# A change to a kernel

A Trainium2 kernel in Tile for eight cores. Each change is traced through the code before it is run; then its result is given, and at the end why.

## The inputs

From the reference program:

~~~python
D_MODEL = 1024
BATCH = 1
SEQ = 1024
DEPTH = 2
CHUNK = 64
Q_BLOCK = 128
N_MEM = 256
EPS = 1e-6
DA_HEADS = 4
DA_DIM = 64
DA_VDIM = 2 * DA_DIM
SB_HEADS = 4
SB_DIM = 64
MLA_HEADS = 4
MLA_NOPE = 64
MLA_ROPE = 32
MLA_V = 64
MLA_Q_RANK = 256
MLA_KV_RANK = 128
ROPE_THETA = 10000.0
NUM_BUCKETS = 32
MAX_DISTANCE = 128
MEM_HEADS = 4
MEM_DIM = 64
D_FF = 4 * D_MODEL
MIX_WIDTH = DA_HEADS * DA_VDIM + SB_HEADS * SB_DIM + MLA_HEADS * MLA_V
IN_SIZES = (DA_HEADS * 2 * DA_DIM, DA_HEADS * 2 * DA_DIM, DA_HEADS * DA_VDIM,
            SB_HEADS * SB_DIM, SB_HEADS * SB_DIM, SB_HEADS * SB_DIM,
            MLA_Q_RANK, MLA_KV_RANK, MLA_ROPE)
IN_COLS = sum(IN_SIZES)
kernel_name = "hybrid_chunk_causal_diff_sb_mla_trunk"
~~~

The reference program's inputs, by name, type and shape, before any split over the cores:

~~~text
x: bfloat16 [1, 1024, 1024]
mem: bfloat16 [1, 256, 1024]
rel_bias: bfloat16 [32, 8]
mix_norm_g: bfloat16 [2, 1024]
w_in: bfloat16 [2, 1024, 2720]
da_q_norm_g: bfloat16 [2, 64]
da_k_norm_g: bfloat16 [2, 64]
da_lambda: bfloat16 [2, 4, 64]
da_subln_g: bfloat16 [2, 128]
sb_out_g: bfloat16 [2, 64]
mla_cq_norm_g: bfloat16 [2, 256]
mla_ckv_norm_g: bfloat16 [2, 128]
w_mla_uq: bfloat16 [2, 256, 384]
w_mla_ukv: bfloat16 [2, 128, 512]
mla_q_norm_g: bfloat16 [2, 96]
mla_k_norm_g: bfloat16 [2, 96]
mla_out_g: bfloat16 [2, 64]
w_out: bfloat16 [2, 1024, 1024]
memx_norm_g: bfloat16 [2, 1024]
mem_norm_g: bfloat16 [2, 1024]
w_mem_q: bfloat16 [2, 1024, 256]
w_mem_kv: bfloat16 [2, 1024, 512]
mem_q_norm_g: bfloat16 [2, 64]
mem_k_norm_g: bfloat16 [2, 64]
w_mem_o: bfloat16 [2, 256, 1024]
ffn_norm_g: bfloat16 [2, 1024]
w_ff1: bfloat16 [2, 1024, 4096]
w_ff2: bfloat16 [2, 4096, 1024]
~~~

## The kernel

This version passes the check below. Parts that the changes do not touch are left out, as marked.

~~~python
import math
from contextlib import ExitStack
import ml_dtypes
import numpy as np
import concourse.bass as bass
from concourse import mybir
F = mybir.dt.float32
B = mybir.dt.bfloat16
H = mybir.dt.float16
FR = mybir.dt.float32r
ACT = mybir.ActivationFunctionType
ALU = mybir.AluOpType
AX = mybir.AxisListType.X
ALL = [list(range(8))]
ROWS = ("core_a", "core_b", "hbm")
EPS = 1e-6
NEG = -1.0e9
L = 2
NW = 6
# ... lines 20 to 38 left out
    one = np.ones((128, 128), np.float32)
# ... lines 40 to 60 left out
def kernel(tc, ins, outs):
    nc = tc.nc
    V, S, G, T = nc.vector, nc.scalar, nc.gpsimd, nc.tensor
# ... lines 64 to 68 left out
    with ExitStack() as es:
        C = es.enter_context(tc.tile_pool(name="const", bufs=1))
        WP = es.enter_context(tc.tile_pool(name="wts", bufs=NW))
        W2 = es.enter_context(tc.tile_pool(name="wsm", bufs=1))
        A = es.enter_context(tc.tile_pool(name="act", bufs=1))
        R2 = es.enter_context(tc.tile_pool(name="rot", bufs=2))
        PS = es.enter_context(tc.psum_pool(name="ps", bufs=4))
        PB = es.enter_context(tc.psum_pool(name="pb", bufs=2))
        D = es.enter_context(tc.tile_pool(name="dram", bufs=1, space=bass.MemoryType.DRAM))
        def ps(shape=None, dt=F):
            return PS.tile(shape or [128, 512], dt, name="ps")
        def big():
            return PB.tile([128, 1024], F, name="big")
        S.preload_act_table_set("natural_log_exp_and_others")
        x = C.tile([128, 1024], F, name="x")
        xb = A.tile([128, 1024], B, name="xb", tag="xo")
        nc.sync.dma_start(out=xb[:], in_=ins["x"][0])
        comb = A.tile([128, 11 * 128], B, name="comb", tag="y")
        nc.sync.dma_start(out=comb[:], in_=com_t[:])
        gslot = {}
        def gain_rows(gt, o, at, name, src, n, rep=1):
            if rep == 1:
                G.dma_start(out=gt[at:at + n, :], in_=src)
            else:
                for i in range(rep):
                    G.dma_start(out=gt[at:at + n, 64 * i:64 * i + 64], in_=src)
# ... lines 95 to 101 stand in the diff
        at = gain_rows(growA, 0, at, "cq", ins["mla_cq_norm_g"][:, :].rearrange("l (k p) -> (l k) p", p=128), 4)
        at = gain_rows(growA, 0, at, "ckv", ins["mla_ckv_norm_g"][:, :], 2)
        win0 = ins["w_in"][0].rearrange("(k p) n -> p k n", p=128)
        def load_in_part(win, wi, ids):
            for i in ids:
                wi[i] = wload(win[:, :, i * 512:min(2720, i * 512 + 512)], (8, min(512, 2720 - i * 512)))
        def load_lat(l):
            wuq = W2.tile([128, 2, 384], B, name="wuq")
            nc.sync.dma_start(out=wuq[:], in_=ins["w_mla_uq"][l].rearrange("(k p) n -> p k n", p=128))
# ... lines 111 to 122 stand in the diff
        pid = nc.sync.partition_id()
        half = nc.sync.snap(pid & 1)
        rope = C.tile([128, 33], F, name="rope")
# ... lines 126 to 140 stand in the diff
            o = ro[0]
            ro[0] += w
            S.dma_start(out=rows[:, o:o + w], in_=ins[key][:, :].rearrange("l n -> (l n)").partition_broadcast(128))
            return rowf[:, o:o + w].rearrange("p (l n) -> p l n", l=layers)
        gdq = rows_bc("da_q_norm_g", 64)
# ... lines 146 to 169 stand in the diff
            pg = ps()
            T.transpose(pg[:, 0:n], gf[:], identf[0:n, 0:n])
            V.tensor_copy(out=gcol[:, o:o + n], in_=pg[:, 0:n])
        gain_cols(growA, 32, 0, "om")
        def gc(name, l, n, per=None):
            o = gslot[name] + l * (per or n)
# ... lines 176 to 181 stand in the diff
            S.activation(t[:, 0:w], ss, ACT.Ln, scale=1.0 / n, bias=epsc[:, 0:1])
# ... lines 183 to 192 stand in the diff
            sv = sq[:, 0:gn * dn].rearrange("p (g d) -> p g d", g=gn)
            S.activation(sv, src3, ACT.Square)
            ss = R2.tile([128, 16], F, name="gss")
            V.reduce_sum(out=ss[:, 0:gn], in_=sv, axis=AX)
            r = R2.tile([128, 16], F, name="grs")
            rsq(r[:, 0:gn], ss[:, 0:gn], dn)
            return r
        def bc(r, gn, dn):
            return r[:, 0:gn].unsqueeze(2).to_broadcast([128, gn, dn])
        def transT(src, n, gain, hl=None, base=0, tag="h"):
            hi, lo = hl or (A.tile([128, 8, 128], B, name="hi_" + tag), A.tile([128, 8, 128], B, name="lo_" + tag))
            for c in range(0, n, 4):
                m = min(4, n - c)
                p = ps()
                for i in range(m):
                    T.transpose(p[:, i * 128:i * 128 + 128], src[:, (c + i) * 128:(c + i + 1) * 128], ident)
                pv = p[:, 0:m * 128].rearrange("p (a b) -> p a b", a=m)
                gv = gain[:, c:c + m].unsqueeze(2).to_broadcast([128, m, 128])
                o = slice(base + c, base + c + m)
                V.tensor_tensor(out=hi[:, o], in0=pv, in1=gv, op=ALU.mult)
                hf = R2.tile([128, 4, 128], F, name="hf", tag="gsq")
                for i in range(m):
                    S.activation(hf[:, i], p[:, i * 128:i * 128 + 128], ACT.Copy, scale=gain[:, c + i:c + i + 1])
                V.tensor_tensor(out=lo[:, o], in0=hf[:, 0:m], in1=hi[:, o], op=ALU.subtract)
            return hi, lo
        def mm2(p, hl, nk, w, first=True, last=True, base=0):
            for k0 in range(0, nk, 4):
                for i in range(2):
                    for k in range(k0, min(k0 + 4, nk)):
                        T.matmul(p, hl[i][:, base + k], w(k), start=(first and k == 0 and i == 0), stop=(last and i == 1 and k == nk - 1))
        def split16(src, hi, lo):
            S.copy(out=hi, in_=src)
            V.tensor_tensor(out=lo, in0=src, in1=hi, op=ALU.subtract)
        def alltoall(dst, src, pat="R p S f -> S p R f"):
# ... lines 227 to 233 stand in the diff
                cc.remote_dma_broadcast_einops(dst, src, remote_sem=recv, repeat=pat)
# ... lines 235 to 240 stand in the diff
        V.memset(k2[64:68], 1.0)
        V.memset(q2[64:128], 0.0)
        memK = C.tile([128, 4, 256], F, name="memK")
        memV = C.tile([128, 4, 2, 128], H, name="memV")
        def load_in(l):
            wi = [None] * 6
            win = ins["w_in"][l].rearrange("(k p) n -> p k n", p=128)
            load_in_part(win, wi, (5, 4))
            wl = load_lat(l)
            load_in_part(win, wi, (0, 1, 3, 2))
            return (wi,) + wl
        li = [0.8 - 0.6 * math.exp(-0.3 * l) for l in range(L)]
# ... lines 253 to 255 left out
        def setup_bias():
            relw = relb[:].to_broadcast([32, 128])
            drs = []
            for v in range(2):
                p = ps()
# ... lines 261 to 285 left out
        def memory_kv():
            nkvf = C.tile([128, 1], F, name="nkvf")
            V.tensor_scalar(out=nkvf[:], in0=kvf, scalar1=-1.0, scalar2=1.0, op0=ALU.mult, op1=ALU.add)
            moutk = A.tile([128, 256], F, name="moutk")
            moutv = A.tile([128, 256], H, name="moutv")
            mf2 = A.tile([128, 2, 1024], F, name="mf", tag="t9")
            for t in range(2):
                mf = mf2[:, t]
                G.tensor_copy(out=mf, in_=memb[:, t])
                r = row_rstd(memb[:, t], 1024)
                hl = transT(mf, 8, gc("memn", 0, 8), hl=(A.tile([128, 8, 128], B, name="hi_m", tag="acc"), A.tile([128, 8, 128], B, name="lo_m", tag="qq")))
                p = ps()
                mm2(p[:, 0:128], hl, 8, lambda k: wmk[:, k])
                kv = R2.tile([128, 2, 64], F, name="mkv")
                S.activation(kv[:].rearrange("p a b -> p (a b)"), p[:, 0:128], ACT.Copy, scale=r[:])
                rg = grp_rstd(kv[:], 2, 64)
                kn = R2.tile([128, 2, 64], F, name="mkn")
                V.tensor_tensor(out=kn[:], in0=kv[:], in1=bc(rg, 2, 64), op=ALU.mult)
                V.tensor_tensor(out=kn[:], in0=kn[:], in1=gek[:].to_broadcast([128, 2, 64]), op=ALU.mult)
                V.tensor_scalar(out=kn[:], in0=kn[:], scalar1=kvf, scalar2=None, op0=ALU.mult)
                V.scalar_tensor_tensor(out=kn[:], in0=kv[:], scalar=nkvf[:], in1=kn[:], op0=ALU.mult, op1=ALU.add)
                knw = kn[:].rearrange("p a b -> p (a b)")
                V.tensor_copy(out=moutv[:, t * 128:t * 128 + 128], in_=knw)
# ... lines 309 to 323 stand in the diff
                V.tensor_copy(out=t[:, 4:6], in_=gc("sbo", l, 1).to_broadcast([128, 2]))
                V.tensor_copy(out=t[:, 6:8], in_=gc("mlo", l, 1).to_broadcast([128, 2]))
                gy.append(t)
            V.tensor_scalar(out=gffn[:], in0=gcol[:, gslot["ffn"]:gslot["ffn"] + 16], scalar1=0.125, scalar2=None, op0=ALU.mult)
        comr = C.tile([128, 3 * 128], FR, name="comr")
        G.tensor_copy(out=comr[:], in_=comb[:, 0:384])
        eye4 = C.tile([4, 4, 128], H, name="eye4")
        G.tensor_copy(out=eye4[:].rearrange("p a b -> p (a b)"), in_=comb[0:4, 896:1408])
        identr, trir, onesr = comr[:, 0:128], comr[:, 128:256], comr[:, 256:384]
        tabr = C.tile([128, 768], FR, name="tabr")
        G.tensor_copy(out=tabr[:], in_=tabf0[:, 0:768])
        sel = C.tile([128, 2], F, name="sel")
        V.tensor_copy(out=sel[:], in_=tabf0[:, 768:770])
# ... lines 337 to 346 stand in the diff
            r1 = row_rstd(x[:], 1024)
            r1q = R2.tile([128, 1], F, name="r1q")
            V.tensor_scalar(out=r1q[:], in0=r1[:], scalar1=0.125, scalar2=None, op0=ALU.mult)
            hl = transT(x[:], 8, gc("mix", l, 8))
            stA = A.tile([128, 8, 256], H, name="stA", tag="t4a")
            stS = A.tile([128, 8, 256], H, name="stS", tag="t4b")
            stB = A.tile([96, 8, 256], F, name="stB", tag="t8a")
            stC = A.tile([128, 8, 516], H, name="stC", tag="t8b")
            rB = A.tile([100, 8, 256], F, name="rB", tag="rB")
            rC = A.tile([128, 8, 516], H, name="rC", tag="rC")
            G.memset(rB[96:100, :, 128:256], 1.0)
            if l == 0:
                drs = setup_bias()
            G.memset(stC[:, :, 128:130], 1.0)
            G.memset(stC[:, :, 450:452], 1.0)
            def proj(i):
                n = min(512, 2720 - i * 512)
                p = ps()
                mm2(p[:, 0:n], hl, 8, lambda k: wi[i][:, k])
                return p
            def units16(tg, dst):
                st = R2.tile([128, 8, 128], H, name="hl16")
                split16(tg, st[:, :, 0:64], st[:, :, 64:128])
                pp = PS.tile([128, 8, 128], H, name="ps")
# ... lines 371 to 373 left out
            def unit_dst(st):
                def go(pp, qk):
                    S.copy(out=st[:, 0:4, qk * 128:qk * 128 + 128], in_=pp[:, 0:4])
                    V.tensor_copy(out=st[:, 4:8, qk * 128:qk * 128 + 128], in_=pp[:, 4:8])
                return go
            def normed(p, qk):
                t = R2.tile([128, 8, 64], F, name="pr")
                S.activation(t[:].rearrange("p a b -> p (a b)"), p[:], ACT.Copy, scale=r1[:])
                rg = grp_rstd(t[:], 8, 64)
                tn = R2.tile([128, 8, 64], F, name="prn")
                V.tensor_tensor(out=tn[:], in0=t[:], in1=bc(rg, 8, 64), op=ALU.mult)
                gg = (gdq if qk == 0 else gdk)[:, l].unsqueeze(1).to_broadcast([128, 8, 64])
                V.tensor_tensor(out=tn[:], in0=tn[:], in1=gg, op=ALU.mult)
                return tn
            def values(src, scale, o, w, lo_o):
                vf = R2.tile([128, 4, 128], F, name="vf", tag="sp")[:, :, 0:w]
                if scale is None:
                    S.copy(out=vf, in_=src)
                else:
                    S.activation(vf, src, ACT.Copy, scale=scale)
                ch = stC[:, :, o:o + w].rearrange("p (h m) t -> p h m t", m=2)
                cl = stC[:, :, lo_o:lo_o + w].rearrange("p (h m) t -> p h m t", m=2)
                V.tensor_copy(out=ch[:, :, 0], in_=vf)
# ... lines 397 to 402 stand in the diff
            S.activation(lat[:, 256:416], p5[:, 0:160], ACT.Copy, scale=r1[:])
            S.activation(lat[:, 0:256], p4[:, 256:512], ACT.Copy, scale=r1[:])
            p0 = proj(0)
            latn = A.tile([128, 384], F, name="latn")
            rq = row_rstd(lat[:, 0:256], 256)
            V.tensor_scalar(out=latn[:, 0:256], in0=lat[:, 0:256], scalar1=rq[:], scalar2=None, op0=ALU.mult)
            rk = row_rstd(lat[:, 256:384], 128)
            V.tensor_scalar(out=latn[:, 256:384], in0=lat[:, 256:384], scalar1=rk[:], scalar2=None, op0=ALU.mult)
            gl3 = A.tile([128, 3], F, name="gl3")
            V.tensor_copy(out=gl3[:, 0:2], in_=gc("cq", l, 2))
            V.tensor_copy(out=gl3[:, 2:3], in_=gc("ckv", l, 1))
            values(p4[:, 0:256].rearrange("p (h t) -> p h t", h=4), r1[:], 258, 64, 322)
# ... lines 415 to 417 left out
            pk = ps()
            mm2(pk[:], lh, 1, lambda k: wukv[:, k], base=2)
            pq = ps()
            mm2(pq[:, 0:384], lh, 2, lambda k: wuq[:, k])
            units16(t0[:], lambda pp: unit_dst(stA)(pp, 0))
# ... lines 423 to 439 left out
            t = R2.tile([128, 8, 64], F, name="pr")
# ... lines 441 to 444 left out
            def dst(pp):
                sv = stS[:].rearrange("p (h c) f -> p h c f", c=2)
# ... lines 447 to 453 left out
            for qk in range(2):
                t = mt[qk]
                rg = grp_rstd(t[:], 4, 96)
                tn = R2.tile([128, 4, 96], F, name="mqn", tag="prn")
                V.tensor_tensor(out=tn[:], in0=t[:], in1=bc(rg, 4, 96), op=ALU.mult)
                gg = gmq if qk == 0 else gmk
                V.tensor_tensor(out=tn[:], in0=tn[:], in1=gg[:, l].unsqueeze(1).to_broadcast([128, 4, 96]), op=ALU.mult)
                cosb = rope[:, 0:16].unsqueeze(1).to_broadcast([128, 4, 16])
                sinb = rope[:, 16:32].unsqueeze(1).to_broadcast([128, 4, 16])
                rt = R2.tile([128, 4, 4, 16], F, name="rt", tag="sp")
                x1, x2 = tn[:, :, 64:80], tn[:, :, 80:96]
# ... lines 465 to 469 left out
                V.tensor_tensor(out=x2, in0=rt[:, 2], in1=rt[:, 3], op=ALU.add)
                p2 = ps()
                for h in range(4):
                    T.transpose(p2[0:96, h * 128:h * 128 + 128], tn[:, h], ident)
                sv = stB[:, :, qk * 128:qk * 128 + 128].rearrange("p (h m) t -> p h m t", m=2)
# ... lines 475 to 483 stand in the diff
            wmq = wmem[:, 0:2048].rearrange("p (a b) -> p a b", a=8)
            wmo = wmem[:, 2048:4096].rearrange("p (a b) -> p a b", a=2)
            nc.sync.dma_start(out=wmq, in_=ins["w_mem_q"][l].rearrange("(k p) n -> p k n", p=128))
            nc.sync.dma_start(out=wmo, in_=ins["w_mem_o"][l].rearrange("(k p) n -> p k n", p=128))
            w1v = ins["w_ff1"][l].rearrange("(k p) n -> p k n", p=128)
            w2v = ins["w_ff2"][l].rearrange("(c k p) n -> c p k n", p=128, k=8)
            def load1(c, pool=None, tag=None):
# ... lines 491 to 501 stand in the diff
                n = b + 1
                p = big() if n > 4 else ps()
                for c in range(0, n, 4):
                    m = min(4, n - c)
                    has = max(0, (c + m) - max(c, n - 2))
                    T.matmul(p[:, c * 128:(c + m) * 128], qq[:, b], rDA[:, c:c + m, 128:256], start=True, stop=(has == 0))
# ... lines 508 to 511 left out
                V.reduce_max(out=mxA[:, b:b + 1], in_=p[:, 0:n * 128], axis=AX)
                if b % 4 == 3:
                    pt = ps()
                    T.transpose(pt[0:4, 0:128], mxA[:, b - 3:b + 1], ident)
                    V.tensor_tensor(out=q2[64:68, b - 3:b + 1], in0=pt[0:4, 0:128].unsqueeze(1).to_broadcast([4, 4, 128]), in1=eye4[:], op=ALU.mult)
            qs = A.tile([128, 4, 128], H, name="qs")
            ql = A.tile([64, 4, 128], H, name="ql")
            qt = R2.tile([128, 2, 4, 128], H, name="qt", tag="sp")
            V.tensor_scalar(out=qt[:, 0], in0=rSB[:, 0:8:2, 0:128], scalar1=sel[:, 0:1], scalar2=None, op0=ALU.mult)
            V.scalar_tensor_tensor(out=qt[:, 1], in0=rSB[:, 1:8:2, 0:128], scalar=sel[:, 1:2], in1=qt[:, 0], op0=ALU.mult, op1=ALU.add)
# ... lines 522 to 524 left out
            acc = A.tile([128, 512], FR, name="acc")
            AT = [None] * 4
            ATA = A.tile([128, 20 * 128], H, name="ATA", tag="t8a")
            def sb_pair(p):
# ... lines 529 to 531 left out
                rl_ = ql[:, p:4].rearrange("p a b -> p (a b)")
# ... lines 533 to 537 left out
                zm = R2.tile([128, 2, 512], FR, name="zm", bufs=1)[:, :, 0:n]
                V.tensor_scalar(out=zm, in0=zp, scalar1=0.0, scalar2=None, op0=ALU.max)
                na = R2.tile([128, 2, 512], F, name="na")[:, :, 0:n]
                V.scalar_tensor_tensor(out=na, in0=zm.bitcast(F), scalar=-2.0, in1=zp, op0=ALU.mult, op1=ALU.add)
                S.activation(na, na, ACT.Exp)
                lg = R2.tile([128, 2, 512], FR, name="lg", bufs=1)[:, :, 0:n]
                S.activation(lg, na, ACT.Ln, bias=1.0)
                for src in (zm, lg):
                    for e in range(2):
                        T.matmul(zp[:, e], trir, src[:, e], start=False, stop=False, skip_group_check=True)
                    T.matmul(zp[:, 0], onesr, src[:, 1], start=False, stop=False, skip_group_check=True)
                if p < 3:
                    for e in range(2):
# ... lines 551 to 563 stand in the diff
                AT[p] = a
            ptoff = [sum(8 - u for u in range(t)) for t in range(8)]
            PT = A.tile([128, 36 * 128], H, name="PT", tag="t9")
            def da_exp(c):
                for t in range(4 * c + 4):
                    b0 = max(t, 4 * c)
                    m = 4 * c + 4 - b0
                    p = ps()
                    T.matmul(p[:, 0:m * 128], rDA[:, t, 128:256], qq[:, b0:b0 + m].rearrange("p a b -> p (a b)"), start=True, stop=False)
                    near = [b for b in (t, t + 1) if b0 <= b < b0 + m]
                    T.matmul(p[:, 0:m * 128], k2[:, t], q2[:, b0:b0 + m].rearrange("p a b -> p (a b)"), start=False, stop=(not near))
                    if near:
                        o = (near[0] - t) * 128
                        T.matmul(p[:, (near[0] - b0) * 128:(near[-1] - b0 + 1) * 128], identr, dT[:, o:o + len(near) * 128], start=False, stop=True)
# ... lines 578 to 584 stand in the diff
            r2M = A.tile([128, 8, 64], F, name="r2M", tag="qq")
            def da_pv(b):
                p = ps()
                for t in range(b + 1):
                    o = (ptoff[t] + b - t) * 128
                    T.matmul(p[:, 0:130], PT[:, o:o + 128], rC[:, t, 0:130], start=(t == 0), stop=False)
                    T.matmul(p[:, 0:128], PT[:, o:o + 128], rC[:, t, 130:258], start=False, stop=(t == b))
                ri = R2.tile([128, 1], F, name="ri")
                V.reciprocal(out=ri[:], in_=p[:, 128:129])
                S.activation(stD[:, b], p[:, 0:128], ACT.Copy, scale=ri[:])
            sb_pair(3)
            da_exp(0)
            sb_pair(2)
            da_exp(1)
# ... lines 599 to 604 stand in the diff
            qt2 = R2.tile([96, 4, 128], F, name="qt2", tag="sp")
            V.tensor_scalar(out=qt2[:], in0=rB[0:96, 0:8:2, 0:128], scalar1=sel[0:96, 0:1], scalar2=None, op0=ALU.mult)
            V.scalar_tensor_tensor(out=qm[0:96], in0=rB[0:96, 1:8:2, 0:128], scalar=sel[0:96, 1:2], in1=qt2[:], op0=ALU.mult, op1=ALU.add)
            mxB = A.tile([128, 4], F, name="mxB")
            for j in range(4):
                n = 2 * j + 2
                p = big() if n > 4 else ps()
                for c in range(0, n, 4):
                    m = min(4, n - c)
                    last = c + m == n
                    T.matmul(p[:, c * 128:(c + m) * 128], qm[0:96, j], rB[0:96, c:c + m, 128:256], start=True, stop=not last)
                    if last:
                        T.matmul(p[:, (n - 2) * 128:n * 128], identr, tabr[:, 256:512], start=False, stop=True)
                V.reduce_max(out=mxB[:, j:j + 1], in_=p[:, 0:n * 128], axis=AX)
            pt = ps()
            T.transpose(pt[0:4, 0:128], mxB[:], ident)
            V.tensor_tensor(out=qm[96:100], in0=pt[0:4, 0:128].unsqueeze(1).to_broadcast([4, 4, 128]), in1=eye4[:], op=ALU.mult)
            for j in range(4):
                p = ps()
# ... lines 624 to 632 left out
            MTA = A.tile([128, 20 * 128], H, name="MTA", tag="t8b")
            for t in range(8):
# ... lines 635 to 637 left out
                p = ps()
                T.matmul(p[:, 0:n], rB[0:100, t, 128:256], qm[:, j:4].rearrange("p a b -> p (a b)"), start=True, stop=False)
# ... lines 640 to 642 left out
                S.activation(a, p[:, 0:n], ACT.Exp)
                MT.append(a)
            for j in range(4):
                p = ps()
                for t in range(2 * j + 2):
                    a = MT[t][:, (j - t // 2) * 128:(j - t // 2 + 1) * 128]
                    T.matmul(p[:, 0:66], a, rC[:, t, 386:452], start=(t == 0), stop=False)
                    T.matmul(p[:, 0:64], a, rC[:, t, 452:516], start=False, stop=(t == 2 * j + 1))
                ri = R2.tile([128, 1], F, name="ri")
# ... lines 652 to 659 stand in the diff
            def out_part(k0, nk, first, last):
                transT(y[:, k0 * 128:(k0 + nk) * 128], nk, gy[l][:, k0:k0 + nk], hl=hl, base=k0)
                for hh in range(2):
                    mm2(po[:, hh * 512:hh * 512 + 512], hl, nk, lambda k: wo[(k0 + k) // 4][:, (k0 + k) % 4, hh * 512:hh * 512 + 512],
                        first=first, last=last, base=k0)
            rv = r2D[:].rearrange("p (h m) f -> p h m f", m=2)
            yd = y[:, 0:512].rearrange("p (h f) -> p h f", h=4)
            V.scalar_tensor_tensor(out=yd, in0=rv[:, :, 1], scalar=nlam[l][:], in1=rv[:, :, 0], op0=ALU.mult, op1=ALU.add)
            rg = grp_rstd(yd, 4, 128)
            V.tensor_tensor(out=yd, in0=yd, in1=bc(rg, 4, 128), op=ALU.mult)
            out_part(0, 4, True, False)
            for z, r2 in ((0, r2S), (1, r2M)):
                rv = r2[:].rearrange("p (h m) f -> p h m f", m=2)
                yz = y[:, 512 + 256 * z:768 + 256 * z].rearrange("p (h f) -> p h f", h=4)
                V.tensor_tensor(out=yz, in0=rv[:, :, 0], in1=rv[:, :, 1], op=ALU.add)
                rg = grp_rstd(yz, 4, 64)
                V.tensor_tensor(out=yz, in0=yz, in1=bc(rg, 4, 64), op=ALU.mult)
# ... lines 677 to 740 stand in the diff
            w2s = [load2(0, 0), load2(0, 1), load2(0, 2), load2(0, 3), load2(1, 0, A, "t9"), load2(1, 1, A, "t8a"), load2(1, 2, A, "rB"), load2(1, 3, A, "rC")]
            for c in range(8):
                w1 = w1s[c]
                p = ps()
                for i in range(4):
# ... lines 746 to 748 left out
                rl = R2.tile([128, 512], F, name="rl", tag="sp")
                S.activation(rl[:], p[:], ACT.Relu)
                V.tensor_tensor(out=fv, in0=rl[:], in1=rl[:], op=ALU.mult)
            if l + 1 < L:
                wnext = load_in(l + 1)
            for hh in range(2):
                po = ps()
                for c in range(4):
                    for k in range(8):
                        T.matmul(po[:], fT[:, 8 * c + k], w2s[4 * hh + c][:, k], start=(c == 0 and k == 0), stop=(c == 3 and k == 7))
                cs = slice(hh * 512, hh * 512 + 512)
                if l + 1 < L:
# ... lines 761 to 768 left out
~~~

## The check

Each version is built for the chip and then run in the instruction-level simulator with its race detector on. The run must end, and the outputs must be finite and agree with the reference within bounds. A version can fail by a data race, a semaphore race, a deadlock, NaN or inf, wrong values, a read of memory that it has not written, or a refusal by the build. The simulator fills memory that was never written with NaN and refuses most reads of bytes that still belong to an earlier tile. Tile gives a tile its slot at its first write; tiles of one tag take their slots in the order in which the code first writes them, while other ready work may be reordered; a deadlock over slots is found when the kernel is built.

## Change 1, to the kernel above

~~~diff
--- before.py
+++ after.py
@@ -95,7 +95,7 @@
             gslot[name] = o + at
             return at + n
         growA = A.tile([32, 128], B, name="growA", tag="qs")
-        growB = A.tile([38, 128], B, name="growB", tag="ql")
+        growB = A.tile([40, 128], B, name="growB", tag="ql")
         V.memset(growA[:], 0.0)
         at = gain_rows(growA, 0, 0, "mix", ins["mix_norm_g"][:, :].rearrange("l (k p) -> (l k) p", p=128), 16)
         at = gain_rows(growA, 0, at, "memn", ins["mem_norm_g"][:, :].rearrange("l (k p) -> (l k) p", p=128), 8)
@@ -111,12 +111,20 @@
             wukv = W2.tile([128, 1, 512], B, name="wukv")
             nc.sync.dma_start(out=wukv[:, 0], in_=ins["w_mla_ukv"][l])
             return wuq, wukv
+        def after(ins, other):
+            if other is not None:
+                tc.add_manual_dep(ins.ins, other.name, mybir.DependencyInfo(mybir.DependencyClass.Sync, mybir.DependencyReason.DATA))
+        gate = [None]
         def wload(view, shape, pool=None, tag=None):
             t = (pool or WP).tile([128, 4096], B, name="w", tag=tag or "w")
             n = shape[0] * shape[1]
             v = t[:, 0:n].rearrange("p (a b) -> p a b", a=shape[0])
-            nc.sync.dma_start(out=v, in_=view)
+            after(nc.sync.dma_start(out=v, in_=view), gate[0])
             return v
+        wmk = A.tile([128, 8, 128], B, name="wmk", tag="mq")
+        memb = A.tile([128, 2, 1024], B, name="memb", tag="t8a")
+        nc.sync.dma_start(out=memb[:], in_=ins["mem"][0].rearrange("(t p) d -> p t d", p=128))
+        nc.sync.dma_start(out=wmk[:], in_=ins["w_mem_kv"][0].rearrange("(k p) n -> p k n", p=128))
         wi0 = [None] * 6
         load_in_part(win0, wi0, (5, 4))
         wlat0 = load_lat(0)
@@ -126,15 +134,10 @@
         nc.sync.dma_start(out=rope[:], in_=rope_t[bass.ds(pid * 128, 128), :])
         tabf0 = A.tile([128, 770], B, name="tabf0", tag="pm")
         nc.sync.dma_start(out=tabf0[:], in_=half_t[bass.ds(half, 1), :, :].rearrange("o p f -> p (o f)"))
-        load_in_part(win0, wi0, (0,))
-        wmk = A.tile([128, 8, 128], B, name="wmk", tag="mq")
-        memb = A.tile([128, 2, 1024], B, name="memb", tag="t8a")
-        nc.sync.dma_start(out=memb[:], in_=ins["mem"][0].rearrange("(t p) d -> p t d", p=128))
-        nc.sync.dma_start(out=wmk[:], in_=ins["w_mem_kv"][0].rearrange("(k p) n -> p k n", p=128))
-        load_in_part(win0, wi0, (1, 3, 2))
+        load_in_part(win0, wi0, (0, 1, 3, 2))
         wnext = (wi0,) + wlat0
-        rows = R2.tile([128, 1344], B, name="rows", tag="zm", bufs=1)
-        rowf = C.tile([128, 832], F, name="rowf")
+        rows = R2.tile([128, 1216], B, name="rows", tag="zm", bufs=1)
+        rowf = C.tile([128, 704], F, name="rowf")
         ro = [0]
         def rows_bc(key, n, layers=L):
             w = layers * n
@@ -146,24 +149,24 @@
         gdk = rows_bc("da_k_norm_g", 64)
         gmq = rows_bc("mla_q_norm_g", 96)
         gmk = rows_bc("mla_k_norm_g", 96)
-        geq = rows_bc("mem_q_norm_g", 64)
         gek = rows_bc("mem_k_norm_g", 64, layers=1)
         relb = C.tile([32, 1], B, name="relb")
         S.dma_start(out=relb[:], in_=ins["rel_bias"][:, :])
         ohs = R2.tile([32, 2, 384], B, name="ohs", tag="lg", bufs=1)
         G.dma_start(out=ohs[:], in_=oh_t[:])
-        lm0 = rows[:, 832:1344].rearrange("p (l a b) -> p l a b", l=L, a=4)
-        G.dma_start(out=rows[:, 832:1344], in_=ins["da_lambda"][:, :, :].rearrange("l a b -> (l a b)").partition_broadcast(128))
+        lm0 = rows[:, 704:1216].rearrange("p (l a b) -> p l a b", l=L, a=4)
+        G.dma_start(out=rows[:, 704:1216], in_=ins["da_lambda"][:, :, :].rearrange("l a b -> (l a b)").partition_broadcast(128))
         at = gain_rows(growB, 32, 0, "sub", ins["da_subln_g"][:, :], 2)
         at = gain_rows(growB, 32, at, "sbo", ins["sb_out_g"][:, :], 2, 2)
         at = gain_rows(growB, 32, at, "mlo", ins["mla_out_g"][:, :], 2, 2)
+        at = gain_rows(growB, 32, at, "meq", ins["mem_q_norm_g"][:, :], 2, 2)
         at = gain_rows(growB, 32, at, "memx", ins["memx_norm_g"][:, :].rearrange("l (k p) -> (l k) p", p=128), 16)
         at = gain_rows(growB, 32, at, "ffn", ins["ffn_norm_g"][:, :].rearrange("l (k p) -> (l k) p", p=128), 16)
         V.tensor_copy(out=x[:], in_=xb[:])
         identf = C.tile([128, 128], F, name="identf")
         V.tensor_copy(out=identf[:], in_=comb[:, 0:128])
         ident = identf[:]
-        gcol = C.tile([128, 70], F, name="gcol")
+        gcol = C.tile([128, 72], F, name="gcol")
         def gain_cols(gt, n, o, tag):
             gf = A.tile([n, 128], F, name="growf", tag=tag)
             V.tensor_copy(out=gf[:], in_=gt[:])
@@ -176,6 +179,7 @@
             return gcol[:, o:o + n]
         epsc = C.tile([128, 1], F, name="epsc")
         V.memset(epsc[:], EPS)
+        pin = tc.keep_in_program_order
         def rsq(out, ss, n):
             t = R2.tile([128, 16], F, name="rsqt")
             w = ss.shape[-1]
@@ -183,10 +187,19 @@
             S.activation(out, t[:, 0:w], ACT.Exp, scale=-0.5)
         def row_rstd(src, n):
             junk = R2.tile([128, 1024], B, name="junk", bufs=1)
-            ss = R2.tile([128, 1], F, name="ss")
-            S.activation(junk[:, 0:n], src, ACT.Square, accum_out=ss[:])
+            ss = R2.tile([128, 2], F, name="ss")
             r = R2.tile([128, 1], F, name="rstd")
-            rsq(r[:], ss[:], n)
+            t = R2.tile([128, 1], F, name="rsqt1")
+            if n < 1024:
+                S.activation(junk[:, 0:n], src, ACT.Square, accum_out=ss[:, 0:1])
+                S.activation(t[:], ss[:, 0:1], ACT.Ln, scale=1.0 / n, bias=epsc[:, 0:1])
+            else:
+                for i in range(2):
+                    S.activation(junk[:, i * 512:i * 512 + 512], src[:, i * 512:i * 512 + 512], ACT.Square, accum_out=ss[:, i:i + 1])
+                b = R2.tile([128, 1], F, name="rsqb")
+                V.tensor_scalar(out=b[:], in0=ss[:, 0:1], scalar1=1.0 / n, scalar2=EPS, op0=ALU.mult, op1=ALU.add)
+                S.activation(t[:], ss[:, 1:2], ACT.Ln, scale=1.0 / n, bias=b[:, 0:1])
+            S.activation(r[:], t[:], ACT.Exp, scale=-0.5)
             return r
         def grp_rstd(src3, gn, dn):
             sq = R2.tile([128, 512], F, name="gsq")
@@ -227,7 +240,9 @@
             with tc.collective(replica_groups=ALL, shared_outs=[dst], sems=1) as cc:
                 (recv,) = cc.sems
                 cc.remote_dma_broadcast_einops(dst, src, remote_sem=recv, rearrange=pat)
+                sent = nc.cur_bb.bb.instructions[-1]
                 cc.wait_inc(recv, 16, acquire=[dst])
+            return sent
         def allgather(dst, src, pat):
             with tc.collective(replica_groups=ALL, shared_outs=[dst], sems=1) as cc:
                 (recv,) = cc.sems
@@ -235,6 +250,10 @@
                 cc.wait_inc(recv, 16, acquire=[dst])
         rDA = C.tile([128, 8, 256], H, name="rDA")
         rSB = C.tile([128, 8, 256], H, name="rSB")
+        ind2 = C.tile([128, 2], F, name="ind2")
+        V.memset(ind2[:], 0.0)
+        V.memset(ind2[0:64, 0:1], 1.0)
+        V.memset(ind2[64:128, 1:2], 1.0)
         k2 = C.tile([128, 8, 128], H, name="k2")
         q2 = C.tile([128, 8, 128], H, name="q2")
         V.memset(k2[64:128], 0.0)
@@ -309,15 +328,17 @@
                 p2 = ps()
                 T.transpose(p2[:, 0:128], knw, ident)
                 V.tensor_copy(out=moutk[:, t * 128:t * 128 + 128], in_=p2[:, 0:128])
-            mallk = A.tile([128, 8, 256], F, name="mallk", tag="t9")
-            allgather(mallk[:], moutk[:], "R p f -> S p R f")
+            return moutk, moutv
+        def memory_ag(moutk, moutv):
+            mallk = WP.tile([128, 4096], B, name="w")[:].bitcast(F).rearrange("p (r f) -> p r f", r=8)
+            allgather(mallk, moutk[:], "R p f -> S p R f")
             mallv = A.tile([128, 8, 256], H, name="mallv", tag="t4b")
             allgather(mallv[:], moutv[:], "R p f -> S p R f")
             for ll in range(2):
-                G.tensor_copy(out=memK[:, 2 * ll:2 * ll + 2], in_=mallk[:, 4 * ll:4 * ll + 2])
+                V.tensor_scalar(out=memK[:, 2 * ll:2 * ll + 2], in0=mallk[:, 4 * ll:4 * ll + 2], scalar1=gc("meq", ll, 1), scalar2=0.125, op0=ALU.mult, op1=ALU.mult)
                 G.tensor_copy(out=memV[:, 2 * ll:2 * ll + 2].rearrange("p a b c -> p a (b c)"), in_=mallv[:, 4 * ll + 2:4 * ll + 4])
         def setup_cols():
-            gain_cols(growB, 38, 32, "omT")
+            gain_cols(growB, 40, 32, "omT")
             for l in range(L):
                 t = C.tile([128, 8], F, name=f"gy{l}")
                 V.tensor_scalar(out=t[:, 0:4], in0=gc("sub", l, 1).to_broadcast([128, 4]), scalar1=1.0 - li[l], scalar2=None, op0=ALU.mult)
@@ -337,10 +358,9 @@
         identh = C.tile([128, 128], H, name="identh")
         V.tensor_copy(out=identh[:], in_=ident)
         kvf = rope[:, 32:33]
-        V.tensor_copy(out=rowf[:], in_=rows[:, 0:832])
+        V.tensor_copy(out=rowf[:], in_=rows[:, 0:704])
         V.tensor_scalar(out=rowf[:, 0:128], in0=rowf[:, 0:128], scalar1=0.125, scalar2=None, op0=ALU.mult)
         V.tensor_scalar(out=rowf[:, 256:448], in0=rowf[:, 256:448], scalar1=96 ** -0.5, scalar2=None, op0=ALU.mult)
-        V.tensor_scalar(out=rowf[:, 640:768], in0=rowf[:, 640:768], scalar1=0.125, scalar2=None, op0=ALU.mult)
         gffn = C.tile([128, 16], F, name="gffn")
         for l in range(L):
             wi, wuq, wukv = wnext
@@ -397,6 +417,8 @@
                 V.tensor_tensor(out=cl[:, :, 0], in0=vf, in1=ch[:, :, 0], op=ALU.subtract)
                 V.tensor_copy(out=ch[:, :, 1], in_=ch[:, :, 0])
                 V.tensor_copy(out=cl[:, :, 1], in_=cl[:, :, 0])
+            if l == 0:
+                mout = memory_kv()
             p5 = proj(5)
             p4 = proj(4)
             lat = A.tile([128, 416], F, name="lat", tag="qm")
@@ -475,9 +497,7 @@
                 src = p2[0:96, :].rearrange("p (h t) -> p h t", h=4)
                 S.copy(out=sv[:, :, 0], in_=src)
                 V.tensor_copy(out=sv[:, :, 1], in_=src)
-            alltoall(rB[0:96], stB[:])
-            if l == 0:
-                memory_kv()
+            gate[0] = alltoall(rB[0:96], stB[:])
             dS, dT = datab
             wo = [wload(ins["w_out"][l, i * 512:i * 512 + 512].rearrange("(k p) n -> p k n", p=128), (4, 1024)) for i in range(2)]
             wmem = WP.tile([128, 4096], B, name="w")
@@ -491,11 +511,11 @@
                 return wload(w1v[:, :, c * 512:c * 512 + 512], (8, 512), pool, tag)
             def load2(hh, c, pool=None, tag=None):
                 return wload(w2v[c][:, :, hh * 512:hh * 512 + 512], (8, 512), pool, tag)
-            w1s = [load1(c) for c in range(3)]
+            w1s = [load1(c) for c in range(2)]
             qq = A.tile([128, 8, 128], H, name="qq")
             V.tensor_copy(out=qq[0:64], in_=rDA[0:64, :, 0:128])
             V.tensor_copy(out=qq[64:128], in_=rDA[0:64, :, 0:128])
-            G.tensor_copy(out=k2[0:64], in_=rDA[0:64, :, 128:256])
+            V.tensor_copy(out=k2[0:64], in_=rDA[0:64, :, 128:256])
             V.tensor_copy(out=q2[0:64], in_=rDA[64:128, :, 0:128])
             mxA = A.tile([128, 8], F, name="mxA")
             for b in range(8):
@@ -551,13 +571,13 @@
                         T.matmul(zp[:, e, 128:n], onesr, acc[:, (p + 1) * 128:512], start=False, stop=True, skip_group_check=True)
                 if p > 0:
                     s1 = R2.tile([128, 2, 512], F, name="s1", tag="na")[:, :, 0:n]
-                    G.tensor_tensor(out=s1, in0=zm.bitcast(F), in1=lg.bitcast(F), op=ALU.add)
+                    pin(G.tensor_tensor(out=s1, in0=zm.bitcast(F), in1=lg.bitcast(F), op=ALU.add))
                     if p == 3:
-                        G.tensor_tensor(out=acc[:, 384:512], in0=s1[:, 0], in1=s1[:, 1], op=ALU.add)
+                        pin(G.tensor_tensor(out=acc[:, 384:512], in0=s1[:, 0], in1=s1[:, 1], op=ALU.add))
                     else:
-                        G.tensor_tensor(out=s1[:, 0], in0=s1[:, 0], in1=s1[:, 1], op=ALU.add)
-                        G.tensor_tensor(out=acc[:, (p + 1) * 128:512], in0=acc[:, (p + 1) * 128:512].bitcast(F), in1=s1[:, 0, 128:n], op=ALU.add)
-                        G.tensor_copy(out=acc[:, p * 128:p * 128 + 128], in_=s1[:, 0, 0:128])
+                        pin(G.tensor_tensor(out=s1[:, 0], in0=s1[:, 0], in1=s1[:, 1], op=ALU.add))
+                        pin(G.tensor_tensor(out=acc[:, (p + 1) * 128:512], in0=acc[:, (p + 1) * 128:512].bitcast(F), in1=s1[:, 0, 128:n], op=ALU.add))
+                        pin(G.tensor_copy(out=acc[:, p * 128:p * 128 + 128], in_=s1[:, 0, 0:128]))
                 o = sum(2 * (4 - u) for u in range(p)) * 128
                 a = ATA[:, o:o + 2 * n].rearrange("p (e f) -> p e f", e=2)
                 S.activation(a, zp, ACT.Exp)
@@ -578,7 +598,6 @@
                     o = (ptoff[t] + b0 - t) * 128
                     S.activation(PT[:, o:o + m * 128], p[:, 0:m * 128], ACT.Exp)
             stD = A.tile([128, 8, 128], F, name="stD", tag="t4a")
-            r2D = A.tile([128, 8, 128], F, name="r2D", tag="t4b")
             stS2 = A.tile([128, 8, 64], F, name="stS2", tag="hi_l")
             r2S = A.tile([128, 8, 64], F, name="r2S", tag="acc")
             stM2 = A.tile([128, 8, 64], F, name="stM2", tag="lo_l")
@@ -599,6 +618,10 @@
             sb_pair(1)
             for b in range(8):
                 da_pv(b)
+            if l == 0:
+                memory_ag(*mout)
+            w1s.append(load1(2))
+            r2D = A.tile([128, 8, 128], F, name="r2D", tag="t4b")
             alltoall(r2D[:], stD[:])
             sb_pair(0)
             qm = A.tile([100, 4, 128], F, name="qm")
@@ -652,8 +675,9 @@
                 V.reciprocal(out=ri[:], in_=p[:, 64:65])
                 for i in range(2):
                     V.tensor_scalar(out=stM2[:, 2 * j + i], in0=p[:, 0:64], scalar1=ri[:], scalar2=sel[:, i:i + 1], op0=ALU.mult, op1=ALU.mult)
-            alltoall(r2M[:], stM2[:])
+            gate[0] = alltoall(r2M[:], stM2[:])
             w1s += [load1(3, A, "t9"), load1(4, A, "t8a"), load1(5, A, "rB"), load1(6, A, "rC"), load1(7)]
+            gate[0] = None
             y = A.tile([128, 1024], F, name="y")
             hl = (A.tile([128, 8, 128], B, name="hi_h"), A.tile([128, 8, 128], B, name="lo_h"))
             po = big()
@@ -677,64 +701,74 @@
                 out_part(4 + 2 * z, 2, False, z == 1)
             for hh in range(2):
                 V.tensor_tensor(out=x[:, hh * 512:hh * 512 + 512], in0=x[:, hh * 512:hh * 512 + 512], in1=po[:, hh * 512:hh * 512 + 512], op=ALU.add)
-            r1 = row_rstd(x[:], 1024)
             hl = transT(x[:], 8, gc("memx", l, 8))
+            junk = R2.tile([128, 1024], B, name="junk", bufs=1)
+            ss = R2.tile([128, 2], F, name="ss")
+            for i in range(2):
+                S.activation(junk[:, i * 512:i * 512 + 512], x[:, i * 512:i * 512 + 512], ACT.Square, accum_out=ss[:, i:i + 1])
+            e2 = R2.tile([128, 1], F, name="e2")
+            V.tensor_tensor(out=e2[:], in0=ss[:, 0:1], in1=ss[:, 1:2], op=ALU.add)
+            V.tensor_scalar(out=e2[:], in0=e2[:], scalar1=EPS / 1024, scalar2=EPS * EPS, op0=ALU.mult, op1=ALU.add)
             p = ps()
-            mm2(p[:, 0:256], hl, 8, lambda k: wmq[:, k])
-            t = R2.tile([128, 8, 64], F, name="pr")
-            S.activation(t[:, 0:4].rearrange("p a b -> p (a b)"), p[:, 0:256], ACT.Copy, scale=r1[:])
-            rg = grp_rstd(t[:, 0:4], 4, 64)
-            tn = R2.tile([128, 8, 64], F, name="prn")
-            V.tensor_tensor(out=tn[:, 0:4], in0=t[:, 0:4], in1=bc(rg, 4, 64), op=ALU.mult)
-            V.tensor_tensor(out=tn[:, 0:4], in0=tn[:, 0:4], in1=geq[:, l].unsqueeze(1).to_broadcast([128, 4, 64]), op=ALU.mult)
-            p2 = ps()
-            for i in range(2):
-                T.transpose(p2[:, i * 128:i * 128 + 128], tn[:, 2 * i:2 * i + 2].rearrange("p a b -> p (a b)"), ident)
+            for hb in range(2):
+                for k0 in (0, 4):
+                    for i in range(2):
+                        for k in range(k0, k0 + 4):
+                            T.matmul(p[:, hb * 128:hb * 128 + 128], wmq[:, k, hb * 128:hb * 128 + 128], hl[i][:, k], start=(k == 0 and i == 0), stop=(k == 7 and i == 1))
             mq = A.tile([128, 2, 128], F, name="mq")
-            S.copy(out=mq[:].rearrange("p a b -> p (a b)"), in_=p2[:, 0:256])
-            sp_ = [ps(), ps(), ps(), ps()]
+            V.tensor_copy(out=mq[:].rearrange("p a b -> p (a b)"), in_=p[:, 0:256])
+            sq = R2.tile([128, 2, 128], F, name="sqm", tag="sp")
+            S.activation(sq[:].rearrange("p a b -> p (a b)"), p[:, 0:256], ACT.Square)
+            sp_ = [ps(), ps()]
             for h in range(4):
                 o = 64 * (h % 2)
-                T.matmul(sp_[h][:, 0:256], mq[o:o + 64, h // 2], memK[o:o + 64, 2 * l + h // 2], start=True, stop=True)
+                T.matmul(sp_[h // 2][:, (h % 2) * 256:(h % 2) * 256 + 256], mq[o:o + 64, h // 2], memK[o:o + 64, 2 * l + h // 2], start=True, stop=True)
+            pss = ps()
+            for hb in range(2):
+                T.matmul(pss[:, 2 * hb:2 * hb + 2], sq[:, hb], ind2[:], start=True, stop=True)
+            rg = R2.tile([128, 4], F, name="rg4")
+            S.activation(rg[:], pss[:, 0:4], ACT.Ln, scale=1.0 / 64, bias=e2[:, 0:1])
+            S.activation(rg[:], rg[:], ACT.Exp, scale=-0.5)
             mx = R2.tile([128, 4], F, name="mx")
             sm = R2.tile([128, 4], F, name="sm")
             pm = A.tile([128, 4, 256], H, name="pm")
+            dg = A.tile([128, 4, 128], H, name="dg")
             for h in range(4):
-                V.reduce_max(out=mx[:, h:h + 1], in_=sp_[h][:, 0:256], axis=AX)
-                V.tensor_scalar(out=mx[:, h:h + 1], in0=mx[:, h:h + 1], scalar1=-1.0, scalar2=None, op0=ALU.mult)
-                S.activation(pm[:, h], sp_[h][:, 0:256], ACT.Exp, bias=mx[:, h:h + 1], accum_out=sm[:, h:h + 1])
-            V.reciprocal(out=sm[:], in_=sm[:])
-            pp = PS.tile([128, 8, 128], H, name="ps")
+                sv = sp_[h // 2][:, (h % 2) * 256:(h % 2) * 256 + 256]
+                V.reduce_max(out=mx[:, h:h + 1], in_=sv, axis=AX)
+                V.scalar_tensor_tensor(out=mx[:, h:h + 1], in0=mx[:, h:h + 1], scalar=-1.0, in1=rg[:, h:h + 1], op0=ALU.mult, op1=ALU.mult)
+                S.activation(pm[:, h], sv, ACT.Exp, scale=rg[:, h:h + 1], bias=mx[:, h:h + 1], accum_out=sm[:, h:h + 1])
+            pp = big()[:].rearrange("p (a b) -> p a b", a=8)
             pmT = A.tile([128, 8, 128], H, name="pmT", tag="qq")
             for h in range(4):
+                V.reciprocal(out=sm[:, h:h + 1], in_=sm[:, h:h + 1])
+                V.tensor_scalar(out=dg[:, h], in0=identh[:], scalar1=sm[:, h:h + 1], scalar2=None, op0=ALU.mult)
                 for i in range(2):
-                    T.transpose(pp[:, h * 2 + i], pm[:, h, i * 128:i * 128 + 128], identh[:])
-            S.copy(out=pmT[:, 0:4], in_=pp[:, 0:4])
-            V.tensor_copy(out=pmT[:, 4:8], in_=pp[:, 4:8])
+                    T.matmul(pp[:, h * 2 + i], pm[:, h, i * 128:i * 128 + 128], dg[:, h], start=True, stop=True)
+                if h % 2 == 1:
+                    S.copy(out=pmT[:, 2 * h - 2:2 * h], in_=pp[:, 2 * h - 2:2 * h])
+                    V.tensor_copy(out=pmT[:, 2 * h:2 * h + 2], in_=pp[:, 2 * h:2 * h + 2])
             po = ps()
             for h in range(4):
                 for i in range(2):
-                    T.matmul(po[:, h * 64:h * 64 + 64], pmT[:, h * 2 + i], memV[:, 2 * l + h // 2, i, (h % 2) * 64:(h % 2) * 64 + 64], start=(i == 0), stop=(i == 1))
-            om = A.tile([128, 4, 64], H, name="om")
-            V.tensor_tensor(out=om[:], in0=po[:, 0:256].rearrange("p (a b) -> p a b", a=4), in1=bc(sm, 4, 64), op=ALU.mult)
-            pp = PS.tile([128, 8, 128], H, name="ps")
-            for i in range(2):
-                T.transpose(pp[:, i], om[:, 2 * i:2 * i + 2].rearrange("p a b -> p (a b)"), identh[:])
+                    T.matmul(po[:, h * 128:h * 128 + 128], memV[:, 2 * l + h // 2, i], pmT[:, h * 2 + i], start=(i == 0), stop=(i == 1))
             omT = A.tile([128, 2, 128], H, name="omT")
-            V.tensor_copy(out=omT[:], in_=pp[:, 0:2])
+            pov = po[:].rearrange("p (a m b) -> p a m b", a=2, m=2)
+            S.copy(out=omT[0:64], in_=pov[0:64, :, 0])
+            V.tensor_copy(out=omT[64:128], in_=pov[64:128, :, 1])
             po = big()
             for hh in range(2):
                 for k in range(2):
                     T.matmul(po[:, hh * 512:hh * 512 + 512], omT[:, k], wmo[:, k, hh * 512:hh * 512 + 512], start=(k == 0), stop=(k == 1))
                 V.tensor_tensor(out=x[:, hh * 512:hh * 512 + 512], in0=x[:, hh * 512:hh * 512 + 512], in1=po[:, hh * 512:hh * 512 + 512], op=ALU.add)
             r1 = row_rstd(x[:], 1024)
-            xn = A.tile([128, 1024], F, name="y")
+            dr_ = R2.tile([128, 128], F, name="dgr", tag="sp")
+            V.tensor_scalar(out=dr_[:], in0=ident, scalar1=r1[:], scalar2=None, op0=ALU.mult)
             h3 = A.tile([128, 8, 128], H, name="h3", tag="hi_h")
             for c in range(2):
-                S.activation(xn[:, c * 512:c * 512 + 512], x[:, c * 512:c * 512 + 512], ACT.Copy, scale=r1[:])
                 p = ps()
                 for i in range(4):
-                    T.transpose(p[:, i * 128:i * 128 + 128], xn[:, (4 * c + i) * 128:(4 * c + i + 1) * 128], ident)
+                    T.matmul(p[:, i * 128:i * 128 + 128], x[:, (4 * c + i) * 128:(4 * c + i + 1) * 128], dr_[:], start=True, stop=True)
                 V.tensor_tensor(out=h3[:, 4 * c:4 * c + 4], in0=p[:].rearrange("p (a b) -> p a b", a=4),
                                 in1=gffn[:, 8 * l + 4 * c:8 * l + 4 * c + 4].unsqueeze(2).to_broadcast([128, 4, 128]), op=ALU.mult)
             fT = A.tile([128, 32, 128], H, name="fT", tag="t8b")
~~~

### Trace

1. Hunks in order.
- `growB` grows from 38 to 40 rows (tag `ql`).
- `after`/`gate` wrap the weight DMA in `wload`. The `wmk` (tag `mq`) and `memb` (tag `t8a`) loads move ahead of the weights.
- `rows` shrinks to 1216 columns and `rowf` to 704. `geq` goes, gain `meq` joins `growB`, and `gcol` becomes 72 wide.
- `pin` is defined, and `row_rstd` splits its square sum.
- `alltoall` returns an instruction, and `ind2` is new.
- `memory_kv` returns its outputs and runs before `proj(5)`. `memory_ag` runs after `da_pv`, with `mallk` in a `w` slot.
- `w1s` starts with two loads, and the third follows `memory_ag`. The `k2` copy moves to VectorE, the GpSimd accumulations are pinned, and `r2D` is declared later.
- Memory attention is rewritten: transposed queries, two score tiles instead of four, diagonal matmuls, new `omT`. The final normalisation goes through `dr_`.

2. Gain rows. `growB` receives sub 2, sbo 2, mlo 2, meq 2, memx 16 and ffn 16, which is 40. `gain_cols(growB, 40, 32, "omT")` writes columns 32 to 71, the last of 72. `meq` uses rep 2, so columns 0 to 63 and 64 to 127 of its rows are both written. The `growf` tile is 512 bytes, the same as `omT`. The call of `setup_cols` is left out of the printed lines, so its place before `memory_ag` cannot be confirmed from them.

3. Row gains. The slices of `rows` are gdq 0–128, gdk 128–256, gmq 256–448, gmk 448–640 and gek 640–704. The lambda block is 704–1216, and `rowf` copies 0:704. The removed scaling of 640:768 belonged to `geq`; its 0.125 reappears as `scalar2=0.125` on `memK`. All agree.

4. `row_rstd`. For n = 1024, `ss[:, 0:1]` and `ss[:, 1:2]` hold the half sums. The bias is ss0/1024 + EPS, and Ln takes ss1/1024 plus that bias, so the total is right. For 256 and 128 only column 0 is written and read. Does `rstd` with two buffers choke, with `r1` held while `memory_kv` makes two more? Each `r` is used only by its own `S.activation(kv...)` and is then free, as `rq` and `rk` come and go beside `r1`. It closes.

5. `w` slots, layer 0. The six `wi` tiles fill the slots. Then first writes come as wo0, wo1, wmem, w1_0, w1_1, mallk, so six again. w1_2 is the seventh and waits for a release; `mallk` frees once `V.tensor_scalar(out=memK...)` has read it. Nothing on that path needs a later sync DMA. w1_7 is the eighth and needs `wo` read by `out_part`, whose operands come from collectives and compute. In layer 1 `mallk` is absent and w1_2 takes the sixth slot. No cycle appears.

6. Shapes and tags of the collective. 4096 bf16 bitcast to 2048 fp32 is 8 × 256, which matches `mallk`. Tag `t4b` goes stS, mallv, r2D in written order. Tag `t9` goes mf, PT, w1_3. `memb` is read by `memory_kv` before `stB` takes `t8a`.

7. Gates. `gate[0]` holds the send of `rB` for wo, wmem's neighbours and w1_0 to w1_2, then the send of `r2M` for w1_3 to w1_7, then None. Both sends precede the gated DMAs in code and need none of them. How the builder treats that edge is not printed.

8. Mathematics of the queries. The old path normalised r1·p, giving p / sqrt(m + EPS/r1²). EPS/r1² = EPS·S/1024 + EPS², exactly `e2`. `pss` holds per-head sums of squares: `sq[:, hb]` is [128 columns, 128 tokens] against `ind2`, so its columns 2hb and 2hb+1 are the heads. Scores use `scale=rg` and bias −max·rg. Values agree.

9. Score matmuls. The lines are `o = 64 * (h % 2)` and `T.matmul(sp_[h // 2][:, (h % 2) * 256:...], mq[o:o + 64, h // 2], memK[o:o + 64, ...], start=True, stop=True)`. By hand:
- h = 0: operand partitions 0–63, tile `sp_[0]`, columns 0–255.
- h = 1: operand partitions 64–127, tile `sp_[0]`, columns 256–511.
- h = 2: partitions 0–63, `sp_[1]`, columns 0–255.
- h = 3: partitions 64–127, `sp_[1]`, columns 256–511.
A [128, 512] fp32 tile is 2048 bytes, one bank. Does the repeated `start` hurt? Each is a one-matmul group in its own columns, so the cleared bits cost nothing.

10. Are the two writers of one bank ordered? Both are on TensorE, with K = 64, so they sit on row tiles 0 and 64. The Trainium skill's PSUM page says different row tiles cannot access one PSUM bank at the same time, that software must synchronise them, and that such writes raise the collision. The TensorE page says matmuls on distinct row groups run concurrently, starting about 4 ns apart; in-order completion does not separate their streaming. h = 0 and h = 1 are adjacent in the queue, with no data dependence and no wait between them, and queue order is all they have. The removed `sp_ = [ps(), ps(), ps(), ps()]` gave each head its own bank; the new list shares one. Columns are disjoint, but the rule goes by bank and quadrant, and both outputs span all four quadrants. The suspicion stands.

11. Remaining places. The `p` and `pss` groups use K = 128, hence one row tile. `pp` is two banks; the copies after h = 1 read bank 0, and h = 2 writes bank 1. S and V reads of one bank are ordered by the tile dependency tracking. `omT` halves read partitions 0–63 and 64–127 of `po` and take even and odd heads, matching `memV` columns. `dr_` is diagonal in r1, so the x matmul is the scaled transpose. PSUM tags: p, two scores and pss use four `ps` buffers.

12. Weighing. Slots, shapes and values close. The pair h = 0 and h = 1 into `sp_[0]` (and h = 2, 3 into `sp_[1]`) is an unordered bank conflict in every schedule that issues them back to back, and layer 0 meets it first. The unprinted gate semantics and the `setup_cols` position are lesser risks. The forecast is a data race by PSUM bank conflict.

Verdict before the run: it fails with a data race (chance of passing: 17 in 100).

### Result

The version failed with a data race.

~~~text
concourse.bass_interp.WorkerRaceCondition: Worker process crashed during simulation: 1 (exit code 1), 2 (exit code 1), 3 (exit code 1), 4 (exit code 1), 5 (exit code 1), 6 (exit code 1), 7 (exit code 1), 8 (exit code 1)
Worker 1 raised bass_rust.PsumBankConflict: PSUM bank conflict (core 0): PE WRITE(ps_1481) and the earlier PE WRITE(ps_1481) both use PSUM bank 0, partitions 0-31, and nothing orders them: the earlier instruction is PE instruction #997 and engine PE is only synchronized with PE instructions through #996. PSUM collision: two Tensor Engine matmuls from different row tiles (stationary operands at SBUF partitions 0 and 64, tiling mode 64x128) write the same PSUM bank quadrant (partitions 0-127 and 0-127) without ordering. The PE array runs different row tiles of one tiling mode concurrently; on tr [cut]
Prior Instruction I-1483 :  PE Matmult wait:S[DVE_88]>=207 out=[dt.float32@ps_1481_set:[[512, 128], [1, 256]]] in=[dt.float32@memK_199_set:[[1024, 64], [1, 256]], dt.float32@mq_1477_set:[[256, 64], [1, 128]]] start_tensor_calc=True stop_tensor_calc=True tile_size=(64, 128) tile_position=(0, 0)  layer=timed_kernel
Current Instruction I-1484 :  PE Matmult out=[dt.float32@ps_1481_set+256:[[512, 128], [1, 256]]] in=[dt.float32@memK_199_set+65536:[[1024, 64], [1, 256]], dt.float32@mq_1477_set+16384:[[256, 64], [1, 128]]] start_tensor_calc=True stop_tensor_calc=True tile_size=(64, 128) tile_position=(64, 0)  update:S[PE_88]+=2 layer=timed_kernel
Prior Instruction Traceback:
File "kernel.py", line 725, in kernel
T.matmul(sp_[h // 2][:, (h % 2) * 256:(h % 2) * 256 + 256], mq[o:o + 64, h // 2], memK[o:o + 64, 2 * l + h // 2], start=True, stop=True)
~~~

## Trying a fix

Step 10 found this fault: I-1483 and I-1484 are its h = 0 and h = 1 writes of `ps_1481`, stationary partitions 0 and 64. Heads 2 and 3 repeat it in `sp_[1]`. Indexing tiles by `h % 2` gives each row tile its own bank and keeps two score tiles.

~~~diff
--- before.py
+++ after.py
@@ -723,5 +723,5 @@
             for h in range(4):
                 o = 64 * (h % 2)
-                T.matmul(sp_[h // 2][:, (h % 2) * 256:(h % 2) * 256 + 256], mq[o:o + 64, h // 2], memK[o:o + 64, 2 * l + h // 2], start=True, stop=True)
+                T.matmul(sp_[h % 2][:, (h // 2) * 256:(h // 2) * 256 + 256], mq[o:o + 64, h // 2], memK[o:o + 64, 2 * l + h // 2], start=True, stop=True)
             pss = ps()
             for hb in range(2):
@@ -735,5 +735,5 @@
             dg = A.tile([128, 4, 128], H, name="dg")
             for h in range(4):
-                sv = sp_[h // 2][:, (h % 2) * 256:(h % 2) * 256 + 256]
+                sv = sp_[h % 2][:, (h // 2) * 256:(h // 2) * 256 + 256]
                 V.reduce_max(out=mx[:, h:h + 1], in_=sv, axis=AX)
                 V.scalar_tensor_tensor(out=mx[:, h:h + 1], in0=mx[:, h:h + 1], scalar=-1.0, in1=rg[:, h:h + 1], op0=ALU.mult, op1=ALU.mult)
~~~

Heads 0 and 2 now share one bank from row tile 0, heads 1 and 3 the other from row tile 64, so queue order suffices within each. The softmax reads the same mapping. Each group is one matmul in its own 256 columns, so a later `start` harms no sum. The `ps` count stays at four. What remains is a fault hidden later, in layer 1's gates or the new output path, which the first run never reached. Chance of passing: 85 in 100.

The patched version passed the check.

The pass confirms the two hunks together; neither ran alone, and the patched version was not run on a chip. The patch cures the fault without added waits and keeps the two score tiles, giving up nothing of the change. One tile per head would also separate the banks, but then `pss` would have to be written before the last of the four, since their exponentials wait for its `rg` and `ps` has four buffers.

## Why change 1 failed

The deciding rule is on the Trainium skill's PSUM page: two TensorE writes from different row tiles may not access one bank at the same time, and software must order them. Before the change four tiles, one per head, protected these lines.

A chip would be harmed: that page measured error 1004 for such writes at four or more fp32 columns per matmul, and these write 256.

The trace in hindsight. The forecast was right, and steps 9 and 10 decided it. Step 12 names the same pair as the message.

Step 2 left the place of `setup_cols` open, since its call is left out, and step 7 left the gate's edge open. The patched version passed with both unchanged, which settles those two doubts for the simulator.

When a change packs several matmuls with K below 128 into fewer PSUM tiles, list for each bank and quadrant the start partitions of the stationary operands that write it; writes from two different row tiles of one tiling mode into one quadrant of a bank with only queue order between them conflict, even in disjoint columns.
